# A change to a kernel

A Trainium2 kernel in raw Bass. Each change is traced through the code before it is run; then its result is given, and at the end why.

## The inputs

From the reference program:

~~~python
D_MODEL = 2048
BATCH = 1
SEQ = 256
DEPTH = 1
EPS = 1e-6
SSD_WIDTH = D_MODEL // 2
SSD_HEAD_DIM = 64
SSD_HEADS = SSD_WIDTH // SSD_HEAD_DIM
SSD_GROUPS = 2
SSD_STATE = 128
SSD_CONV = 4
SSD_CHUNK = 128
ATT_WIDTH = D_MODEL - SSD_WIDTH
ATT_HEAD_DIM = 128
ATT_HEADS = ATT_WIDTH // ATT_HEAD_DIM
ATT_KV_HEADS = 4
IDX_HEADS = 16
IDX_HEAD_DIM = 64
IDX_TOPK_MAX = 256
Q_BLOCK = 128
D_FF = 4 * D_MODEL
MIX_WIDTH = SSD_WIDTH + ATT_WIDTH
DT_COL_SCALE = 0.1
N_Z = SSD_WIDTH
N_BC = SSD_GROUPS * SSD_STATE
CONV_CH = SSD_WIDTH + 2 * N_BC
N_DT = SSD_HEADS
N_Q = ATT_HEADS * ATT_HEAD_DIM
N_KV = ATT_KV_HEADS * ATT_HEAD_DIM
N_QI = IDX_HEADS * IDX_HEAD_DIM
N_KI = IDX_HEAD_DIM
N_WI = IDX_HEADS
IN_SIZES = (N_Z, CONV_CH, N_DT, N_Q, N_KV, N_KV, N_QI, N_KI, N_WI)
IN_WIDTH = N_Z + CONV_CH + N_DT + N_Q + 2 * N_KV + N_QI + N_KI + N_WI
N_MIXERS = 4
FOX_HEADS = 16
FOX_HEAD_DIM = D_MODEL // FOX_HEADS
LRU_WIDTH = 2688
LRU_BLOCKS = 16
CONV_WIDTH = 4
LRU_C = 8.0
def setup_inputs(seed=0):
    out = dict(first_inputs(seed))
    for name, value in second_inputs(seed + 1).items():
        if name != "x":
            out[name + "_2"] = value
    return out
def setup_inputs(seed=0):
    import zlib
    import numpy as np
    out = dict(_drawn_inputs(seed))
    spreads = {}
    factors = {'conv_b': 6.945,
     'g_ssd': 12.521,
     'g_q': 8.0,
     'g_k': 8.0,
     'g_kidx': 4.6,
     'g_mlp': 3.274,
     'fox_b_f_2': 24.48,
     'norm_g_2': 8.0}
    for name, (base, spread) in spreads.items():
        noise = np.random.default_rng([zlib.crc32(name.encode()), seed]).standard_normal(out[name].shape)
        drawn = base * np.exp(spread * noise) if base else spread * noise
        out[name] = __import__('jax').numpy.asarray(drawn.astype(out[name].dtype))
    for name, factor in factors.items():
        out[name] = (out[name] * factor).astype(out[name].dtype)
    return out
~~~

## The kernel

This version passes the check below. Parts that the changes do not touch are left out, as marked.

~~~python
from contextlib import ExitStack
import concourse.bass as bass
from concourse import mybir
P = 128
TOK = 256
NT = TOK // P
D = 2048
KT = D // P
EPS = 1e-6
NEG = -1e30
SSD_W, HEADS_S, HD_S, GROUPS, STATE, TAPS = 1024, 16, 64, 2, 128, 4
HPG = HEADS_S // GROUPS
# ... lines 13 to 27 left out
HEADS_F = 16
F = 4 * D
HALF = F // 2
UP = HALF // 512
DOWN = D // 512
HT = HALF // P
# ... lines 34 to 38 left out
SLOTS = HALF // (2 * P)
UNITS = (3, 5, 6, 8, 9, 11, 12)
SUMMED = 2 * len(UNITS)
# ... lines 42 to 52 left out
def hybrid_then_fox(nc, x, g_mix, w_in, conv_w, conv_b, dt_bias, a_log, d_skip, g_ssd, g_q, g_k,
# ... lines 54 to 56 left out
    with ctx:
        def sem(name):
            return ctx.enter_context(nc.semaphore(name))
# ... lines 60 to 87 left out
        def combinations(start, at, which):
            end = start
            for i in which:
                end = summed_blocks(end, at, i)
            return end
        FEW, MORE = range(2), range(2, len(UNITS))
# ... lines 94 to 124 left out
        at = region(at, [("QI", [P, HEADS_I // 2, TOK], F32), ("R", [P, 2, 512], F32)],
                    [("QT", [P, HEADS_A, TOK], F32), ("KTt", [P, KV_A, TOK], F32)])
        at = region(at, [("KI2", [P, NT, 2 * HD_I], F32), ("KIT", [P, TOK], F32), ("SC", [P, 3 * P], F32),
                         ("WK", [P, TOK], F32), ("GT", [P, TOK], F32), ("EQ", [P, TOK], F32),
                         ("CS", [P, TOK], F32), ("M8", [P, 8], F32)],
                    [("Lm", [P, 4, 3 * P], F32), ("V", [P, NT, KV_A * HD], F32)])
        assert combinations(arena, "b", MORE) <= arena + 4 * NT * D
        at = region(arena, [("HB", [P, NT, D], F32)], [("FQ", [P, HEADS_F, TOK], F32)])
        low = region(at, [("hh", [P, HT, TOK], F32R), ("hl", [P, HT, TOK], F32R), ("RB", [P, 2, 512], F32)])
        combinations(low, "g", FEW)
        region(at, [("hh_hl", [P, 2 * HT, TOK], F32)])
        region(at, [("G1", [P, D], F32)])
        at = region(at, [("FK", [P, HEADS_F, TOK], F32)])
        region(at, [("NPf", [P, KT, 2 * HEADS_F], F32R), ("NRf", [P, KT, HEADS_F], F32)])
        low = region(at, [("FV", [P, NT, D], F32), ("PTf", [P, HEADS_F, 3 * P], F32)])
        region(low, [("Lf", [P, 2, 3 * P], F32),
                    ("FS", [P, 10, NT * HEADS_F], F32), ("FB", [P, HEADS_F], F32),
                    ("CT", [HEADS_F, TOK], F32),
                    ("BT", [P, 8, 3 * P], F32), ("Uf", [P, P], F32), ("ONE", [P, P], F32),
                    ("FST", [P, 16], F32), ("RCf", [P, TOK], F32)],
               [("FTT", [2 * HEADS_F, TOK], F32)])
        SM, VB, PR, PC, SQS, DTS, FMm, Um, Vm, MK = (T[n] for n in "SM VB PR PC SQS DTS FMm Um Vm MK".split())
        CB, BM, Y, XD, E, GS, XC, PTm, XDD, ST = (T[n] for n in "CB BM Y XD E GS XC PTm XDD ST".split())
        GR = T["GR"]
        U, Q, K, Z, QI, R, QT, KTt, KI2, KIT = (T[n] for n in "U Q K Z QI R QT KTt KI2 KIT".split())
        SC, WK, GT, EQ, CS, M8, Lm, V = (T[n] for n in "SC WK GT EQ CS M8 Lm V".split())
        HB, FQ, hh, hl, RB, FK, G1, FV, PTf = (T[n] for n in "HB FQ hh hl RB FK G1 FV PTf".split())
        Lf, FS, FB, CT, BT, Uf, ONE = (T[n] for n in "Lf FS FB CT BT Uf ONE".split())
        kept_x = nc.dram_tensor("kept_x", (TOK, D), F32).ap().rearrange("(t p) n -> p t n", p=P)
        kept_turned = nc.dram_tensor("kept_turned", (P, 2 * len(SPILLED), 2, TOK), F32).ap()
        sums = nc.dram_tensor("key_sums", (HEADS_F, TOK), F32).ap()
        FST, G = T["FST"], T["G"]
        narrow = {0: (T["NHm"], T["NRm"], T["NLm"]), 2: (T["NPf"][:, :, 0:HEADS_F], T["NRf"], T["NPf"][:, :, HEADS_F:])}
        NPf = T["NPf"]
        SMT, FTT = T["SMT"], T["FTT"]
        RCm, RCf = T["RCm"], T["RCf"]
        bank = [ctx.enter_context(nc.psum_tensor(f"bank{i}", [P, 512], F32)) for i in range(8)]
        acc = [[bank[0], bank[1]], [bank[2], bank[3]]]
        side = bank[4:8]
        raw_landed = [sem(f"raw_landed{i}") for i in range(4)]
# ... lines 165 to 170 stand in the diff
        x_landed = [sem(f"x_landed{i}") for i in range(8)]
        g_landed = sem("g_landed")
        narrow_landed = sem("narrow_landed")
        narrow_high = sem("narrow_high")
        narrow_low = sem("narrow_low")
        g1_landed = sem("g1_landed")
        vec_landed = sem("vec_landed")
        gs_landed = sem("gs_landed")
        fb_landed = sem("fb_landed")
        sums_stored = sem("sums_stored")
        bias_landed = sem("bias_landed")
        bias_ready = sem("bias_ready")
        x_kept = sem("x_kept")
        x_back = sem("x_back")
        turned_kept = sem("turned_kept")
        turned_back = [sem(f"turned_back{i}") for i in range(2)]
        comb_part = sem("comb_part")
        comb_sums = sem("comb_sums")
        comb_high = sem("comb_high")
        comb_low = sem("comb_low")
        mixed_right = sem("mixed_right")
        mixed_part = sem("mixed_part")
        mixed_sums = sem("mixed_sums")
        mixed_high = sem("mixed_high")
        mixed_low = sem("mixed_low")
        pair_part = sem("pair_part")
        pair_side = sem("pair_side")
        pair_early = sem("pair_early")
        consts_ready = sem("consts_ready")
        pool_order = sem("pool_order")
        dve_order = sem("dve_order")
        act_order = sem("act_order")
        sum_ready = sem("sum_ready")
        ssq_ready = sem("ssq_ready")
        var_ready = sem("var_ready")
        std_ready = sem("std_ready")
        gmix_landed = sem("gmix_landed")
        gains_ready = sem("gains_ready")
        piece_landed = [sem(f"piece_landed{k}") for k in range(KT)]
        piece_high = sem("piece_high")
# ... lines 211 to 252 left out
        B_HALF = UP + 2 * DOWN
        def up_acc(half, n):
            return 2 * n - (1 if half == 0 and n else 0)
        O_DOWN = [up_acc(half, UP) for half in range(2)]
# ... lines 257 to 265 left out
        wide_chunks = ({B_FOX + n for n, (kind, _) in enumerate(FOX) if n and kind in TFORM}
                       | {b0 + half * B_HALF + n for b0 in (B_M1, B_M2) for half in range(2) for n in range(UP)}
                       - narrow_chunks)
        PHASES = {b: (1, 1) for b in narrow_chunks}
        PHASES.update((b, (3, 0)) for b in wide_chunks)
        for b0 in (B_M1, B_M2):
            for half in range(2):
                first = b0 + half * B_HALF + (half == 0)
                lead, rest = ((3, 2), (3, 0)) if half else ((1, 3), (1, 0))
                PHASES.update((b, rest) for b in wide_chunks if first <= b < first + UP)
                PHASES[first, 0] = lead
# ... lines 277 to 328 left out
        def summed_unit(m, half, i):
            return SUMMED * (m // 3) + half * len(UNITS) + i
        def mixed_unit(m, half, c, i):
            return MIXED * (m // 3) + (2 * half + c) * len(UNITS) + i
# ... lines 333 to 336 left out
        def combos(m, i):
            at = "g" if i in FEW else "bx"[m // 3]
            cs, ch, cl = (T[f"{n}{at}{i}"] for n in ("CS", "CH", "CL"))
            tile = 2 * UNITS[i]
# ... lines 341 to 345 left out
        def left(tile, k):
            return P if k == 0 and tile // 2 in UNITS else TOK
        def after_slot(b, s):
            return 4 * b + s + 1
# ... lines 350 to 371 left out
        def bc(ap, n):
            return ap.unsqueeze(2).broadcast_to([P, ap.shape[1], n])
        def heads(ap, n):
            return ap.rearrange("p (h d) -> p h d", d=n)
        def ctr(k):
            return (slice(0, P), slice(P, 3 * P))[k]
        @block.sync
        def _(sp):
            def chunk(w, b, j, k0, col):
                if not (isinstance(b, int) and b == 0):
                    sp.wait_ge(chunk_used, 4 * b + j - 3)
                src = w[k0 * P:(k0 + 4) * P, col].rearrange("(k p) n -> p k n", p=P)
                sp.dma_start(slot(raw, b, j), src).then_inc(raw_landed[j], 16)
            def panel(w, b, k0, col):
                for j in range(4):
                    chunk(w, b, j, k0 + 4 * j, slice(col, col + 512))
            def turned_part(i):
                k0, k1 = SPILLED[i]
                return XHL[:, k0:k1, :, :].bitcast(F32), kept_turned[:, 2 * i:2 * i + 2, :, :]
            def turned_store(i):
                here, there = turned_part(i)
                sp.dma_start(there, here).then_inc(turned_kept, 16)
            def turned_load(m, i):
                if i == 0:
                    sp.wait_ge(turned_kept, 96 * (m // 3 + 1))
                here, there = turned_part(i)
                sp.dma_start(here, there).then_inc(turned_back[i // 3], 16)
            def half_panels(w, b, col, kept={}, after={}):
                for j in range(4):
                    sp.wait_ge(chunk_used, 4 * b + j - 3)
                    c, r = col + 256 * (j // 2), 8 * P * (j % 2)
                    sp.dma_start(slot(raw, b, j).rearrange("p a (c n) -> p (a c) n", n=256),
                                 w[r:r + 8 * P, c:c + 256].rearrange("(k p) n -> p k n", p=P))\
                      .then_inc(raw_landed[j], 16)
                    if j in kept:
                        at = (slice(0, P), kept[j] // 2, slice(1024 * (kept[j] % 2), 1024 * (kept[j] % 2) + 1024))
                        sp.wait_ge(sum_ready, 12)
                        sp.dma_start(kept_x[at], X[at]).then_inc(x_kept, 16)
                    if j in after:
                        after[j]()
# ... lines 412 to 417 stand in the diff
                    b = b0 + half * B_HALF
# ... lines 419 to 425 stand in the diff
                        if half == 0 and n >= 2:
                            turned_store(n - 2)
                    for c in range(2):
                        for i in range(SLOTS):
                            bi, j = b + UP + 4 * c + i // 4, i % 4
                            sp.wait_ge(chunk_used, 4 * bi + j - 3)
                            r = half * HALF + 2 * P * i
                            sp.dma_start(slot(raw, bi, j).rearrange("p (k c) n -> p k (c n)", k=2),
# ... lines 434 to 446 stand in the diff
            def x_part(i, c0, width):
                cols = slice(c0, c0 + width)
                sp.dma_start(X[:, :, cols], x[0].rearrange("(t p) n -> p t n", p=P)[:, :, cols])\
                  .then_inc(x_landed[i], 16)
            x_part(0, 0, 256)
            for k in range(KT):
                sp.dma_start(slot(raw, B_WIN, k // 4)[:, k % 4, :], w_in[0][k * P:(k + 1) * P, C_QI:C_QI + 512])\
                  .then_inc(piece_landed[k], 16)
                if k % 2 == 0 and k < KT - 2:
                    x_part(k // 2 + 1, 128 * k + 256, 256)
            for n in range(1, len(WIN)):
                for j in range(4):
                    chunk(w_in[0], B_WIN + n, j, 4 * j, slice(WIN[n][1], WIN[n][1] + 512))
                    if n == 1 and j == 2:
                        narrow_weights(w_in[0], narrow[0][1], C_KI, W_KW, 0)
                        narrow_weights(w_in[0], narrow[0][1], C_DT, HEADS_S, W_KW)
            for n in range(DOWN):
                panel(w_out[0], B_WOUT + n, 0, 512 * n)
            mlp(w_up[0], w_down[0], B_M1)
            for n, (kind, col) in enumerate(FOX):
                if kind in TFORM and n:
                    half_panels(fox_w_in[0], B_FOX + n, col)
                else:
                    panel(fox_w_in[0], B_FOX + n, 0, col)
                if n == 0:
                    narrow_weights(fox_w_in[0], narrow[2][1], 3 * D, HEADS_F, 0)
            for n in range(DOWN):
                panel(fox_w_out[0], B_FOUT + n, 0, 512 * n)
                if n == 0:
                    sp.dma_start(G1[:, :], norm_g[0, 1].unsqueeze(0).broadcast_to([P, D])).then_inc(g1_landed, 16)
            mlp(mlp_w1[0], mlp_w2[0], B_M2, norm_g[0, 3])
            for t in range(NT):
                for q in range(4):
                    cols = slice(512 * q, 512 * q + 512)
                    sp.wait_ge(x_final, 4 * t + q + 1)
                    sp.dma_start(out[0, t * P:(t + 1) * P, cols], X[:, t, cols]).then_inc(out_stored, 16)
            sp.wait_ge(out_stored, 128)
        def landed(b, j):
            return 16 * b
        def split(b, j):
            return 4 * b + j - 3
        @block.gpsimd
        def _(pool):
            def causal(t):
                pool.memset(t[:, :], 0.0).then_inc(pool_order, 1)
            def causal_select(t):
                for c in (0, 2 * P):
                    last = pool.affine_select(out=t[:, c:c + P], in_=t[:, c:c + P], compare_op=ALU.is_ge,
                                              fill=NEG, base=0, pattern=[[-1, P]], channel_multiplier=1)
                return last
# ... lines 497 to 520 left out
            pool.wait_ge(chunk_used, 4 * B_FOX)
# ... lines 522 to 547 left out
        def _(act):
# ... lines 549 to 559 left out
            def take_quarter(m, q):
                if m == 1:
                    act.wait_ge(chunk_used, 4 * (B_WOUT + DOWN - 1) + q + 1)
# ... lines 563 to 590 left out
            def square_sums(which, q, src):
                act.wait_ge(ssq_ready, 4 * which + q + 1)
                after(act.activation(junk[:, :], src[0], ACT.Square, accum_out=ssq[:, 0, q:q + 1]))
                act.activation(junk[:, :], src[1], ACT.Square, accum_out=ssq[:, 1, q:q + 1]).then_inc(ssq_ready, 1)
            def squares(which, q):
                if which == 2:
                    act.wait_ge(chunk_used, 4 * (B_FOUT + q) + 4)
                    square_sums(which, q, [acc[(O_FOUT + q) % 2][t][:, :] for t in range(NT)])
                else:
                    act.wait_ge(sum_ready, 4 * (which - which // 3) + q + 1)
                    src = HB if which == 4 else X
                    square_sums(which, q, [src[:, t, 512 * q:512 * q + 512] for t in range(NT)])
# ... lines 603 to 612 left out
            def take(kind, o, n, b):
                if kind in ("xbc", "fq", "fk"):
                    return
                act.wait_ge(chunk_used, 4 * b + 4)
# ... lines 617 to 634 left out
            def mlp(b0, o0, u0, which):
                m = 3 if which == 4 else 1
                def pair_slot(b, half, c, s):
                    if s in UNITS:
                        i = UNITS.index(s)
                        n = mixed_unit(m, half, c, i)
# ... lines 641 to 646 left out
                def whole(u, o, b):
                    act.wait_ge(chunk_used, 4 * b + 4)
# ... lines 649 to 651 left out
                def part(u, o, b, j):
                    act.wait_ge(chunk_used, 4 * b + j + 1)
# ... lines 654 to 664 left out
                def hidden(j, half, n, b):
                    if j >= 2:
                        if half == 0 and n == 0:
                            return
                        u, e, wide, tile = up_acc(half, n), 1, False, 4 * n
                    else:
                        n, b = n - 1, b - 1
                        if n < 0:
                            return
                        u, e, wide, tile = up_acc(half, n + 1) - 1, 3, half == 0 and n == 0, 4 * n + 2
                        if wide:
                            tile = 4 * n
                    o, u = o0 + half * O_HALF + u, u0 + half * U_HALF[0] + u
                    if j % 2:
                        high(u, half, tile, wide)
                        if tile // 2 - 1 in UNITS:
                            i = UNITS.index(tile // 2 - 1)
                            act.wait_ge(comb_sums, summed_unit(m, half, i) + 1)
                            for cs, ch, _ in combos(m, i):
                                ins = act.activation(ch, cs, ACT.Copy)
                            ins.then_inc(comb_high, 1)
                    elif wide:
                        whole(u, o, b)
                    else:
                        part(u, o, b, e)
                for half in range(2):
                    b = b0 + half * B_HALF
                    if half:
                        act.wait_ge(pair_part, parts(m, 0, 1) + 5)
                    for n in range(UP):
                        for j in range(4):
                            if n or j >= (2 if half else 3 if which == 1 else 4):
                                hi(b + n, j)
                            if which == 4 and half == 0 and (n, j) in ((1, 2), (2, 0), (2, 2), (3, 0)):
                                squares(3, (2 * n + j // 2) - 3)
                            if n or j:
                                hidden((j - 1) % 4, half, n - (j == 0), b + n - (j == 0))
                    od = o0 + half * O_HALF + O_DOWN[half]
                    for c in range(2):
                        bp = b + UP + 4 * c
                        for s in range(SLOTS):
                            pair_slot(bp, half, c, s)
# ... lines 707 to 713 stand in the diff
                                    act.activation(RB[:, 0, :], acc[od % 2][0][:, :], ACT.Copy)\
                                       .then_inc(acc_freed[od % 2][0], 1)
                            if half and c and s in (2, 4):
                                squares(which, s // 2 - 1)
                            if half and c and which == 1 and s == 15:
                                take_quarter(2, 0)
                                take_quarter(2, 1)
                    if half == 0:
                        hi(b + UP + 8, 0)
                        hi(b + UP + 8, 1)
            def piece(k):
                act.wait_ge(piece_landed[k], 16)
                h, w = (slot(z, B_WIN, k // 4)[:, k % 4, :] for z in (wh, raw))
                act.activation(h, w, ACT.Copy).then_inc(piece_high, 1)
            def first_squares(q):
                act.wait_ge(x_landed[2 * q], 16)
                act.wait_ge(x_landed[2 * q + 1], 16)
                for t in range(NT):
                    ins = act.activation(junk[:, :], X[:, t, 512 * q:512 * q + 512], ACT.Square,
                                         accum_out=ssq[:, t, q:q + 1])
                    if t < NT - 1 or q < 3:
                        after(ins)
                if q == 3:
                    ins.then_inc(ssq_ready, 1)
            act.dma_start(GR[:, :], g_mix[0].rearrange("(k p) -> k p", p=P)).then_inc(gmix_landed, 16)
            wait_full(act, "gmix")
            free(act.activation(gT[:, 0:KT], side_bank("gmix")[:, 0:KT], ACT.Copy), "gmix")
            wait_emptied(act, "gmix")
            for n in range(8):
                if n == 0:
                    piece(0)
                take_pair(0, n)
                if n:
                    piece(2 * n)
                piece(2 * n + 1)
                if n in (2, 4):
                    first_squares(n // 2 - 1)
            hi(B_WIN + 1, 0)
            first_squares(2)
# ... lines 753 to 883 left out
            def fox_part(n, j):
                acc_o = fox_acc(n) + j // 2
                act.wait_ge(chunk_used, 4 * (B_FOX + n) + j + 1)
# ... lines 887 to 920 left out
            def fox_high(n):
                act.wait_ge(chunk_used, 4 * (B_FOUT - 1) + n // 2 + 1)
# ... lines 923 to 988 left out
            for t in range(NT):
                if t == 0:
                    act.wait_ge(norm_tokens, 1)
                else:
                    act.wait_ge(chunk_used, 4 * (B_FOUT + DOWN))
# ... lines 994 to 1022 left out
        def _(dve):
# ... lines 1024 to 1105 left out
            def add_panel(o, b, q, dst, scale=None, first=False):
                dve.wait_ge(chunk_used, 4 * b + 4)
                cols = slice(512 * q, 512 * q + 512)
                for t in range(NT):
                    src = acc[o % 2][t][:, :]
                    if first:
# ... lines 1112 to 1118 left out
            def take(kind, o, n, b):
                dve.wait_ge(chunk_used, 4 * b + 4)
# ... lines 1121 to 1176 left out
            def mlp(b0, o0, u0, dst, m):
# ... lines 1178 to 1202 left out
                def hidden(j, half, n):
# ... lines 1204 to 1213 left out
                    o, u = o0 + half * O_HALF + u, u0 + half * U_HALF[0] + u
                    mixed = tile // 2 - 1 in UNITS
                    if j % 2:
                        low(u, half, tile, wide)
                        if mixed:
                            combos_low(half, UNITS.index(tile // 2 - 1))
                    else:
                        if mixed:
                            i = UNITS.index(tile // 2 - 1)
                            combos_sums(half, i, u - 1)
                            dve.wait_ge(comb_sums, summed_unit(m, half, i) + 1)
                        square(u, o, wide)
                def combos_sums(half, i, u):
                    s0, s1, s2, s3 = (combo(m, i, q)[0] for q in range(4))
                    a11, a21, a12, a22 = (RB[:, k, t * P:(t + 1) * P] for k in range(2) for t in range(2))
                    n = summed_unit(m, half, i)
                    if m == 3 and i >= 2:
                        dve.wait_ge(x_kept, 64)
                        dve.wait_ge(ssq_ready, 17)
                    if half:
                        dve.wait_ge(chunk_used, 4 * (b0 + B_HALF))
                    dve.wait_ge(sq_ready, 2 * u + 2)
                    dve.tensor_tensor(s0, a22, a21, ALU.add).then_inc(comb_part, 1)
                    dve.tensor_tensor(s2, a11, a21, ALU.subtract)
                    dve.wait_ge(comb_part, 2 * n + 1)
                    dve.tensor_tensor(s1, s0, a11, ALU.subtract).then_inc(comb_part, 1)
                    dve.wait_ge(comb_part, 2 * n + 2)
                    dve.tensor_tensor(s3, a12, s1, ALU.subtract).then_inc(comb_sums, 1)
                def combos_low(half, i):
                    dve.wait_ge(comb_high, summed_unit(m, half, i) + 1)
                    for cs, ch, cl in combos(m, i):
                        ins = dve.tensor_tensor(cl, cs, ch.bitcast(F32), ALU.subtract)
                    ins.then_inc(comb_low, 1)
                def pair_slot(b, half, c, s):
                    j = s % 4
                    if s not in UNITS:
                        lo(b + s // 4, j)
                        return
                    i = UNITS.index(s)
# ... lines 1253 to 1259 stand in the diff
                    dve.tensor_tensor(w[1], w[3], w[1], ALU.subtract).then_inc(mixed_right, 1)
                    dve.wait_ge(mixed_right, n + 1)
                    dve.tensor_tensor(ts[:, 2, :], w[0], w[1], ALU.add).then_inc(mixed_part, 1)
                    dve.wait_ge(mixed_part, n + 1)
                    dve.tensor_tensor(ts[:, 0:2, :], slot(raw, b + s // 4, j)[:, 2:4, :],
                                      ts[:, 2:3, :].broadcast_to([P, 2, 512]), ALU.subtract).then_inc(mixed_sums, 1)
                    dve.wait_ge(mixed_sums, n + 1)
                    lo(b + s // 4, j)
                    dve.wait_ge(mixed_high, n + 1)
                    at = i % 2
                    dve.tensor_tensor(TL[at][:, :, :], TS[at][:, :, :], TH[at][:, :, :].bitcast(F32), ALU.subtract)\
                       .then_inc(mixed_low, 1)
                def add(t, c, src, first=False):
                    d = dst[:, t, 512 * c:512 * c + 512]
                    if first:
                        return dve.tensor_scalar(d, src, scale[:, t:t + 1], None, ALU.mult)
                    return dve.scalar_tensor_tensor(out=d, in0=src, scalar=scale[:, t:t + 1], in1=d,
                                                    op0=ALU.mult, op1=ALU.add)
                def products(b, half, c, o):
                    r0, r1 = RB[:, 0, :], RB[:, 1, :]
                    first = m == 3 and half == 0
                    if c:
                        q6, q7, p5 = side[1], side[2], side[3]
                        freed = [(pair_side, 8 * (m // 3) + 4 * half + i + 1) for i in range(4)]
                    else:
                        q6, q7, p5 = acc[o % 2][1], acc[(o + 1) % 2][0], acc[(o + 1) % 2][1]
# ... lines 1286 to 1292 stand in the diff
                        dve.wait_ge(*freed[1])
                        dve.wait_ge(pair_part, n + 1)
                        dve.tensor_tensor(r0, r1, p5[:, :], ALU.add).then_inc(pair_part, 1)
                    def rest():
                        dve.wait_ge(pair_part, n + 2)
                        add(0, q + 1, r0, first).then_inc(pair_part, 1)
                        dve.tensor_tensor(r1, r1, q7[:, :], ALU.add).then_inc(freed[2][0], 1)
                        dve.wait_ge(*freed[2])
                        dve.wait_ge(pair_part, n + 3)
                        dve.tensor_tensor(r0, r1, p5[:, :], ALU.add).then_inc(freed[3][0], 1)
                        dve.wait_ge(*freed[3])
                        add(1, q + 1, r0, first).then_inc(pair_part, 1)
                        if half and c and m == 3:
                            add(1, q, r1).then_inc(pair_part, 1)
                    return upper, rest
                def direct(b, half):
                    n = parts(m, half, 0)
                    dve.wait_ge(chunk_used, 4 * (b + 4))
                    dve.wait_ge(pair_part, n + 4)
                    dve.tensor_tensor(RB[:, 0, :], side[2][:, :], RB[:, 1, :], ALU.add).then_inc(pair_part, 1)
                    add(0, 0, side[0][:, :])
                    add(0, 1, side[1][:, :])
                    add(1, 1, side[3][:, :])
                    dve.wait_ge(pair_part, n + 5)
                    add(1, 0, RB[:, 0, :], m == 3 and half == 0).then_inc(pair_part, 1)
                    dve.wait_ge(pair_part, n + 6)
                    if half:
                        for q in range(2):
                            dve.engine_nop().then_inc(sum_ready, 1)
                def direct_first(o, half):
                    dve.wait_ge(pair_early, 2 * (m // 3) + half + 1)
                    dve.wait_ge(pair_part, parts(m, half, 1) + 4)
                    dve.tensor_tensor(RB[:, 0, :], acc[o % 2][1][:, :], RB[:, 1, :], ALU.add)\
                       .then_inc(acc_freed[o % 2][1], 1)
                    add(0, 2, acc[o % 2][0][:, :]).then_inc(acc_freed[o % 2][0], 1)
                def direct_last(o, half):
                    dve.wait_ge(acc_freed[o % 2][1], o // 2 + 1)
                    add(1, 2, RB[:, 0, :], m == 3).then_inc(pair_part, 1)
                    dve.wait_ge(pair_part, parts(m, half, 1) + 5)
                def direct_second(b, o):
                    dve.wait_ge(chunk_used, 4 * (b + 4))
                    for t in range(NT):
                        add(t, 3, acc[(o + 1) % 2][t][:, :]).then_inc(acc_freed[(o + 1) % 2][t], 1)
                for half in range(2):
                    b, od = b0 + half * B_HALF, o0 + half * O_HALF + O_DOWN[half]
                    for n in range(UP):
# ... lines 1339 to 1343 left out
                    for c in range(2):
                        bp = b + UP + 4 * c
                        for s in range(SLOTS):
                            pair_slot(bp, half, c, s)
                            if c == 0 and s < 3:
                                hidden((s - 1) % 4, half, UP - (s == 0))
                            if half == 0 and c == 0 and m == 3 and s == 7:
                                inverse_square(3, 17)
                            if c and s == 1:
                                direct(b + UP, half)
                            if s == UNITS[-1] + 2:
                                upper, rest = products(bp, half, c, od)
                                upper()
                            if s == UNITS[-1] + (3 if half and c and m == 3 else 2):
# ... lines 1358 to 1363 left out
                    if half == 0:
                        lo(b + UP + 8, 0)
                        direct_first(od + 2, 0)
                        lo(b + UP + 8, 1)
                        direct_second(b + UP + 4, od + 2)
# ... lines 1369 to 1780 left out
            def last_sums(o, add):
                mine = [rstd[:, 5, t:t + 1] for t in range(NT)]
                def summed_up(t, c):
                    if t == NT - 1 and c:
                        dve.wait_ge(chunk_used, 4 * B_END)
# ... lines 1786 to 1876 left out
        def _(pe):
# ... lines 1878 to 1882 left out
            def rows(b, j, o_par, first, last, k0, h=XH, l=XL, tokens=range(NT), used=chunk_used):
                pe.wait_ge(lo_ready, split(b, j))
                for kk in range(4):
                    for t in tokens:
# ... lines 1887 to 1889 left out
                        pe.matmul(o, sh, mh, start=first and kk == 0, stop=False)
                        pe.matmul(o, sh, ml, start=False, stop=False)
                        mm = pe.matmul(o, sl, mh, start=False, stop=last and kk == 3)
                if used is not None:
                    mm.then_inc(used, 1)
            def cols(b, j, o_par, first, last, k0):
                pe.wait_ge(lo_ready, split(b, j))
                for kk in range(4):
                    mm = k_tile(b, j, kk, o_par, first and kk == 0, last and kk == 3, k0 + kk)
                mm.then_inc(chunk_used, 1)
            def half_cols(b, o, back=0):
                for j in range(4):
# ... lines 1902 to 1917 left out
                    mm.then_inc(chunk_used, 1)
                    yield j
            def k_tile(b, j, kk, o_par, first, last, k):
                for f in range(4):
# ... lines 1922 to 1924 left out
                    pe.matmul(o, sh, mh, start=first and f % 2 == 0, stop=False, skip_group_check=True)
                    pe.matmul(o, sh, ml, start=False, stop=False, skip_group_check=True)
                    mm = pe.matmul(o, sl, mh, start=False, stop=last, skip_group_check=True)
# ... lines 1928 to 1934 left out
            def opening_panel():
# ... lines 1936 to 1940 left out
                for k in range(KT):
# ... lines 1942 to 1947 left out
                    if k % 4 == 3:
                        mm.then_inc(chunk_used, 1)
# ... lines 1950 to 1985 left out
            def normed_panel(m, b, o):
# ... lines 1987 to 1996 left out
                for k in range(KT):
# ... lines 1998 to 2004 left out
                    if k % 4 == 3:
                        mm.then_inc(chunk_used, 1)
                    if k == 1:
                        pe.wait_ge(sum_ready, 4 * (m - 1) + 2)
                        for n in (2, 3):
                            turn_token(m, n, 1)
                    elif k % 4 == 1 and k < 12:
                        turn_quarter(m, k // 4 + 1)
            def panel(form, b, o, plan={}, slot=0):
                acc_wait(o)
                for j in range(4):
                    if form is cols:
                        cols(b, j, o % 2, j == 0, j == 3, 4 * j)
                    else:
                        rows(b, j, o % 2, j == 0, j == 3, 4 * j)
                    side_work(plan, slot + j)
            def three(bk, a, w, first=False, last=False):
                pe.matmul(bk[:, :], a[0], w[0], start=first, stop=False)
                pe.matmul(bk[:, :], a[0], w[1], start=False, stop=False)
                return pe.matmul(bk[:, :], a[1], w[0], start=False, stop=last)
            def eight(b, s, banks, early=None):
                j = s % 4
                pe.wait_ge(lo_ready, split(b + s // 4, j))
                order = [(k, t, c) for k in range(2) for t in range(NT) for c in range(2)]
                if early is not None:
                    order.sort(key=lambda at: at[2])
                for n, (k, t, c) in enumerate(order):
                    a = [z[:, 2 * s + k, t * P:(t + 1) * P] for z in (hh, hl)]
                    mm = three(banks[2 * t + c], a, [slot(z, b + s // 4, j)[:, 2 * k + c, :] for z in (wh, wl)],
                               s == 0 and k == 0, s == SLOTS - 1 and k == 1)
                    if early is not None and n == 3:
                        mm.then_inc(early, 1)
                mm.then_inc(chunk_used, 1)
            def seven(m, b, half, c, s, banks, sums):
                j, i = s % 4, UNITS.index(s)
                n, first, last = summed_unit(m, half, i), i == 0, s == UNITS[-1]
                w11, w_right, w21, w22 = ([slot(z, b + s // 4, j)[:, q, :] for z in (wh, wl)] for q in range(4))
                t4, t1, t2 = ([th, tl] for _, th, tl in mixes(i))
                s1, s2, s3, s4 = (combo(m, i, q)[1:] for q in range(4))
                a11, a12 = ([z[:, 2 * s + k, 0:P] for z in (hh, hl)] for k in range(2))
                a22 = [z[:, 2 * s + 1, P:2 * P] for z in (hh, hl)]
                p1, q6, q7, p5 = sums
                pe.wait_ge(lo_ready, split(b + s // 4, j))
                three(p1, a11, w11, first, last)
# ... lines 2049 to 2059 stand in the diff
                    for n in range(UP):
                        if half == 0 and n == 0 and m == 3:
                            normed_panel(m, b, o)
                        elif half == 0 and n == 0:
                            first_panel(cols, m, b, o)
                        else:
                            for j in half_cols(b + n, o + up_acc(half, n),
                                               48 * (m // 3 + 1) if half and n == 0 else 0):
                                pass
                    od = o + O_DOWN[half]
                    for c in range(2):
                        bp = b + UP + 4 * c
                        sums = [acc[od % 2][0], acc[od % 2][1], acc[(od + 1) % 2][0], acc[(od + 1) % 2][1]]
                        banks = side
                        if c:
                            sums, banks = side, [acc[(od + 2 + i % 2) % 2][i // 2] for i in range(4)]
                        for s in range(SLOTS):
                            if c == 0:
                                pe.wait_ge(hl_ready, 2 * (u + (s if half else up_acc(half, s // 2 + 1))) + 2)
                            if s == 0 and half:
                                pe.wait_ge(pair_part, parts(m, 0, 1) + 4)
                            if s == (0 if c else UNITS[0]):
                                acc_wait(od + 2 * c)
                                acc_wait(od + 2 * c + 1)
                            if c and s == UNITS[0]:
                                pe.wait_ge(pair_part, parts(m, 0, 0) + 6)
                            if s in UNITS:
                                seven(m, bp, half, c, s, banks, sums)
                            elif not (half and c and s >= SLOTS - 2):
                                eight(bp, s, banks, pair_early if c and s == SLOTS - 1 else None)
                            if half and c and m == 1 and s == 13:
                                pe.wait_ge(pair_side, 8)
                                turn_quarter(2, 0)
                last_slots(m, bp, banks)
            def last_slots(m, b, banks):
                def blocks(s, t, c):
                    for k in range(2):
                        a = [z[:, 2 * s + k, t * P:(t + 1) * P] for z in (hh, hl)]
                        mm = three(banks[2 * t + c], a, [slot(z, b + s // 4, s % 4)[:, 2 * k + c, :] for z in (wh, wl)],
                                   False, s == SLOTS - 1 and k == 1)
                    return mm
                for n, (s1, c1) in enumerate([(s, c) for c in range(2) for s in (SLOTS - 2, SLOTS - 1)] if m == 1 else []):
# ... lines 2102 to 2105 left out
                    if c1:
                        mm.then_inc(chunk_used, 1)
# ... lines 2108 to 2111 left out
                for t, c in [(t, c) for t in range(NT) for c in range(2)] if m == 3 else []:
                    for s in (SLOTS - 2, SLOTS - 1):
# ... lines 2114 to 2116 left out
                        if t and c:
                            mm.then_inc(chunk_used, 1)
# ... lines 2119 to 2158 left out
            def fill(name):
# ... lines 2160 to 2268 left out
                else:
                    pe.wait_ge(step["lf_ready"], 1)
                    pe.wait_ge(consts_ready, 4)
                    first, second = FS[:, 7, 0:HEADS_F], FS[:, 7, HEADS_F:]
                    pe.matmul(bk[0:HEADS_F, 0:P], first, Uf[:, :], start=True, stop=True)
                    pe.matmul(bk[0:HEADS_F, P:TOK], first, ONE[:, :], start=True, stop=False)
# ... lines 2275 to 2320 left out
            for t in range(NT):
                for j in (2, 3):
# ... lines 2323 to 2326 left out
                    rows(B_FOUT + n, j, (O_FOUT + n) % 2, False, j == 3, 4 * j, tokens=[t],
                         used=chunk_used if t else norm_tokens if j == 3 else None)
# ... lines 2329 to 2346 left out
~~~

## The check

Each version is built for the chip and then run in the instruction-level simulator with its race detector on. The run must end, and the outputs must be finite and agree with the reference within bounds. A version can fail by a data race, a semaphore race, a deadlock, NaN or inf, wrong values, a read of memory that it has not written, or a refusal by the build. The simulator fills memory that was never written with NaN and refuses most reads of bytes that still belong to an earlier tile.

## Change 1, to the kernel above

~~~diff
--- before.py
+++ after.py
@@ -165,6 +165,7 @@
         hi_ready = sem("hi_ready")
         lo_ready = sem("lo_ready")
         chunk_used = sem("chunk_used")
+        unit_done = sem("unit_done")
         acc_freed = [[sem(f"acc_freed{p}{b}") for b in range(2)] for p in range(2)]
         side_full = [sem(f"side_full{i}") for i in range(4)]
         side_free = [sem(f"side_free{i}") for i in range(4)]
@@ -412,6 +413,10 @@
             def narrow_weights(w, dst, col, width, n0):
                 sp.dma_start(dst[:, :, n0:n0 + width], w[:, col:col + width].rearrange("(k p) n -> p k n", p=P))\
                   .then_inc(narrow_landed, 16)
+            def kept_back(m):
+                sp.wait_ge(unit_done, mixed_unit(m, 0, 2, 0))
+                for q in range(3, 6):
+                    turned_load(m, q)
             def mlp(w_a, w_b, b0, last_gain=None):
                 m = 3 if last_gain is not None else 1
                 for half in range(2):
@@ -419,7 +424,7 @@
                     if half == 0:
                         panel(w_a, b, 0, half * HALF)
                     else:
-                        half_panels(w_a, b, half * HALF, after={0: lambda: [turned_load(m, q) for q in range(3, 6)]})
+                        half_panels(w_a, b, half * HALF, after={0: lambda: kept_back(m)})
                     for n in range(1, UP):
                         kept = {1: {1: 0, 3: 1}, 2: {1: 2, 3: 3}} if half == 0 and last_gain is not None else {}
                         half_panels(w_a, b + n, half * HALF + 512 * n, kept.get(n, {}))
@@ -434,13 +439,14 @@
                                          w_b[r:r + 2 * P, PAIR * c:PAIR * c + PAIR].rearrange("(k p) n -> p k n", p=P))\
                               .then_inc(raw_landed[j], 16)
                             if half == 0 and c and i == 15:
+                                sp.wait_ge(unit_done, mixed_unit(m, 0, 1, len(UNITS) - 1))
                                 for q in range(3):
                                     turned_load(m, q)
                             if half and c and last_gain is not None and i == 1:
                                 sp.dma_start(G[:, :], last_gain.unsqueeze(0).broadcast_to([P, D])).then_inc(g_landed, 16)
                     if half and last_gain is not None:
                         sp.wait_ge(x_kept, 64)
-                        sp.wait_ge(chunk_used, after_slot(b + UP + 4, UNITS[-1]))
+                        sp.wait_ge(unit_done, mixed_unit(m, half, 1, len(UNITS)))
                         for i in range(4):
                             at = (slice(0, P), i // 2, slice(1024 * (i % 2), 1024 * (i % 2) + 1024))
                             sp.dma_start(X[at], kept_x[at]).then_inc(x_back, 16)
@@ -707,7 +713,7 @@
                             if c == 0 and s < 3:
                                 hidden((s - 1) % 4, half, UP - (s == 0), b + UP - (s == 0))
                             if s == UNITS[-1] + 2:
-                                act.wait_ge(chunk_used, after_slot(bp, UNITS[-1]))
+                                act.wait_ge(unit_done, mixed_unit(which, half, c, len(UNITS)))
                                 if c:
                                     act.activation(RB[:, 0, :], side[0][:, :], ACT.Copy).then_inc(pair_side, 1)
                                 else:
@@ -1253,7 +1259,10 @@
                     n = mixed_unit(m, half, c, i)
                     w = [slot(raw, b + s // 4, j)[:, q, :] for q in range(4)]
                     dve.wait_ge(raw_landed[j], landed(b + s // 4, j))
-                    dve.wait_ge(chunk_used, after_slot(b, UNITS[i - 2]) if i >= 2 else 4 * b)
+                    if i >= 2:
+                        dve.wait_ge(unit_done, n - 1)
+                    else:
+                        dve.wait_ge(chunk_used, 4 * b)
                     if half == 0 and c == 0 and i == 0:
                         dve.wait_ge(turned_kept, 96 * (m // 3 + 1))
                     ts = TS[i % 2]
@@ -1286,7 +1295,7 @@
                         freed = [(acc_freed[(o + i // 2) % 2][i % 2], (o + i // 2) // 2 + 1) for i in range(4)]
                     n, q = parts(m, half, c), 2 * c
                     def upper():
-                        dve.wait_ge(chunk_used, after_slot(b, UNITS[-1]))
+                        dve.wait_ge(unit_done, mixed_unit(m, half, c, len(UNITS)))
                         dve.wait_ge(*freed[0])
                         dve.tensor_tensor(r1, q6[:, :], r0, ALU.add).then_inc(freed[1][0], 1)
                         add(0, q, r0, first).then_inc(pair_part, 1)
@@ -2049,11 +2058,11 @@
                 three(banks[0], a12, w21)
                 pe.wait_ge(comb_low, n + 1)
                 three(banks[1], s4, w22)
-                three(q7, s3, w_right, first, last)
+                three(q7, s3, w_right, first, last).then_inc(chunk_used, 1)
                 pe.wait_ge(mixed_low, mixed_unit(m, half, c, i) + 1)
                 three(p5, s1, t1, first, last)
                 three(q6, s2, t2, first, last)
-                three(banks[2], a22, t4).then_inc(chunk_used, 1)
+                three(banks[2], a22, t4).then_inc(unit_done, 1)
             def mlp(m, b0, o0, u0):
                 for half in range(2):
                     b, o, u = b0 + half * B_HALF, o0 + half * O_HALF, u0 + half * U_HALF[0]
~~~

### Trace

1. The hunks in order.
 - 165: new semaphore `unit_done`.
 - 412: new `kept_back(m)` on the sync queue: a wait on `unit_done`, then `turned_load` of parts 3 to 5 into XHL.
 - 419: the half 1 `after` hook calls `kept_back(m)`.
 - 434: an added `unit_done` wait before `turned_load` of parts 0 to 2; the reload of X from `kept_x` waits `unit_done` instead of `chunk_used`.
 - 707: ScalarE's copy of the first sum bank into RB waits `unit_done`.
 - 1253: VectorE's wait before it writes TS for i >= 2.
 - 1286: `upper()` waits `unit_done` before it reads q6 and p5.
 - 2049: in `seven`, the `chunk_used` increment moves up to the q7 group; the `banks[2]` group increments `unit_done`.

2. Counts. `mixed_unit(m, half, c, i)` is `MIXED * (m // 3) + (2 * half + c) * len(UNITS) + i`, with seven units. TensorE calls `seven` for every s in UNITS, per half and per c, so 28 increments per mlp and 56 in all. MIXED is in a part left out, but `dve.wait_ge(mixed_sums, n + 1)` with one increment per unit already fixes it: were it not 28, m = 3 would wait for a count that the increments reach at another unit. After unit n, `unit_done` is n + 1. Only TensorE increments it, and the Trainium skill's TensorE page says matmuls complete in program order, so each value names one unit.

3. What remains unread when `chunk_used` rises early? After `three(q7, s3, w_right, first, last).then_inc(chunk_used, 1)` the groups are `three(p5, s1, t1, ...)`, `three(q6, s2, t2, ...)`, `three(banks[2], a22, t4)`. The weight operands t1, t2, t4 come from `mixes(i)`, the TH and TL tiles, not from `slot(wh, ...)` or `slot(wl, ...)`. w11, w21, w22 and w_right are all used at or before q7. So wh and wl of the slot are free. `three` returns its last matmul, which carries the increment.

4. Is raw still read by VectorE or ScalarE when the early increment lets the sync queue refill it? VectorE reads `slot(raw, b + s // 4, j)[:, 2:4, :]` into TS, then `dve.wait_ge(mixed_sums, n + 1)`, then `lo(b + s // 4, j)`. TensorE starts the unit with `pe.wait_ge(lo_ready, split(...))`, so the low halves, and the TS sums before them, are complete. The high halves feed the low ones. After that the TL subtraction reads only TS and TH. The raw refill for slot s + 4 is therefore safe before TL is finished. The chain closes at the `lo_ready` wait.

5. TS, TH and TL reuse. VectorE's new wait is `unit_done` >= n - 1 for i >= 2. Unit i writes TS[i % 2], last used by unit n - 2, whose completion makes the count n - 1. For m = 1, half 0, c = 0: i = 2 (slot 6) waits 1, unit 0 at slot 3; i = 4 (slot 9) waits 3, unit 2; i = 6 (slot 12) waits 5, unit 4 at slot 9. For m = 3, half 1, c = 1, i = 6: n = 55, waits 54, unit 53 done. All right.
 TH is written by ScalarE (its lines are left out); its reads of TS need `mixed_sums`, incremented after this wait, and `dve.wait_ge(mixed_high, n + 1)` then orders TL.
 For i = 0 and 1, `chunk_used >= 4 * b` needs the previous pass's slot 15 complete, or the up panels; slot 15 follows slot 12's last matmul in TensorE order, so the early increment of slot 12 does not weaken it.

6. Does the replaced wait also guard the raw or wl slot? `raw_landed[j]` is waited on just before, and the load of slot s is issued after `chunk_used` reaches slot s - 4. In slot 6 that is slot 2. The guard stands independently of the unit wait.

7. Reload of XHL at half 0, c = 1, i = 15. The chunk wait is 4 * bi + 3 - 3 with bi the fourth block: slots 0 to 11 counted. Slot 11 is unit index 5, whose count may now come early. The new wait is `mixed_unit(m, 0, 1, 6)` = 13 for m = 1, which is reached when unit 12 (index 5 of c = 1) has finished. That restores exactly the old point. Unit index 6 uses TS[0], TH[0], TL[0]; is it disturbed by parts 0 to 2? The layout is left out, but the guarantee is unchanged from before, slot 11 inclusive, so the new version neither adds nor removes a race.

8. Parts 3 to 5: `half_panels(...)` at j = 0 waits 4 * (b0 + 16) - 3, B_HALF being 8 + 8 = 16, so slot 12 of c = 1 counted. Slot 12 is unit index 6, and its count may be early; `kept_back` waits `mixed_unit(m, 0, 2, 0)` = 14 (42 for m = 3), all units of half 0. The hook runs after the j = 0 load. Its m is the one local to the sync `mlp`. The old guarantee is again restored.

9. Could these waits stall the sync queue for ever? At i = 15 the load of slot 15 has been issued, and unit 5 needs slots up to 11 only. In `kept_back` unit 6 needs slot 12, issued long before. Neither unit needs a later DMA. The wait for 56 before the X reload comes after all loads of half 1, c = 1. No cycle.

10. X reload: the combination tiles "x" lie over X for m = 3 and are read by s1 and s2 after the early increment of slot 12. `mixed_unit(3, 1, 1, 7)` = 28 + 21 + 7 = 56 is reached only with the last unit's `banks[2]` group, after p5 and q6. Closed.

11. ScalarE passes `which`, not m, to `mixed_unit`. It is 4 or 1; 4 // 3 is 1 and 1 // 3 is 0, the same as m = 3 and m = 1. For which = 4, half 0, c = 0: 28 + 7 = 35, the seventh unit of that pass. The read of p1 follows the last write of p1. At s = 14 ScalarE has already issued the TH work of slot 12, so the wait does not block its own producer.

12. VectorE's `upper()` has m, half and c from `products` and the enclosing `mlp`. It reads q6 and later p5, both written after the early increment; the wait for the full seven units covers them. q7 was written earlier still. This is the bank pair where a stale `chunk_used` wait would have collided, and it was converted. At s = 14 TL of slot 12 has been issued on the same queue, so no deadlock.

13. Other `chunk_used` waits that might land on a unit slot. In c = 0 and c = 1 the sync loads guard the slot's raw, wh and wl, closed by steps 3 and 4. `direct` and `direct_second` use 4 * (b + 4), after slot 15. `combos_sums` in half 1 waits 4 * (b0 + B_HALF), slot 15 again, before rewriting CS, CH, CL. The load of G at i = 1 of c = 1 waits 4 * bi - 2, slot 13 of c = 0, past unit 6. FOX panel `4 * b + 4` waits are later. The narrow FOX weights go after j = 3, which waits 4 * B_FOX. In each case but those sync loads a later slot's increment implies the unit's tail.

14. One more semaphore: 256 exist per core and the total cannot be formed from the printed lines. Roughly a hundred are visible, so one more is not a plain overflow. No operand or tile shape changes.

15. Weighing: the riskiest new access is the refill and rewriting that the early `chunk_used` permits while p5, q6 and `banks[2]` still run. Slot buffers close by step 3 and step 4, mixed tiles by `dve.wait_ge(unit_done, n - 1)`, sum banks by the waits for seven units, XHL and X by 13, 14 and 56. No fault is found; residual doubt rests on left-out lines 641 to 646 and on unseen overlays. The forecast is a pass.

Verdict before the run: it passes the check (chance of passing: 88 in 100).

### Result

The version passed the check.

## Why change 1 passed

A near version failed with a data race:

~~~text
RaceCondition: Single-core race (core 0)
WRITE(XHL_72) without proper synchronization with prior op READ(TH1_65) which is PE instruction #3979, but this WRITE is only synchronized with PE instructions through #3970. The current op is SDMA packets on HWDGE queue of SP (qSPDynamicHW) engines 0,1,2,3,4,5,6,7,8,9,10,11,12,13,14,15 (#152 on engine 0).
Prior Instruction I-11881 :  PE Matmult out=[dt.float32@bank1_set:[[512, 128], [1, 512]]] in=[dt.float32r@TH1_65_set:[[1536, 128], [1, 512]], dt.float32r@hl_138_set+6016:[[8192, 128], [1, 128]]] start_tensor_calc=False stop_tensor_calc=False tile_size=(128, 128) tile_position=(0, 0)  update:S[unit_done]++1
[cut]
~~~

From that version to this one:

~~~diff
--- before.py
+++ after.py
@@ -414,4 +414,8 @@
                 sp.dma_start(dst[:, :, n0:n0 + width], w[:, col:col + width].rearrange("(k p) n -> p k n", p=P))\
                   .then_inc(narrow_landed, 16)
+            def kept_back(m):
+                sp.wait_ge(unit_done, mixed_unit(m, 0, 2, 0))
+                for q in range(3, 6):
+                    turned_load(m, q)
             def mlp(w_a, w_b, b0, last_gain=None):
                 m = 3 if last_gain is not None else 1
@@ -421,5 +425,5 @@
                         panel(w_a, b, 0, half * HALF)
                     else:
-                        half_panels(w_a, b, half * HALF, after={0: lambda: [turned_load(m, q) for q in range(3, 6)]})
+                        half_panels(w_a, b, half * HALF, after={0: lambda: kept_back(m)})
                     for n in range(1, UP):
                         kept = {1: {1: 0, 3: 1}, 2: {1: 2, 3: 3}} if half == 0 and last_gain is not None else {}
@@ -436,4 +440,5 @@
                               .then_inc(raw_landed[j], 16)
                             if half == 0 and c and i == 15:
+                                sp.wait_ge(unit_done, mixed_unit(m, 0, 1, len(UNITS) - 1))
                                 for q in range(3):
                                     turned_load(m, q)
~~~

The easiest place to break was the reload of XHL in half 0. Moving the `chunk_used` increment to the q7 group frees the weight slot while `p5`, `q6` and `banks[2]` still read the TH and TL tiles. At `i == 15` the load's own wait, `4 * bi + j - 3`, covers slots 0 to 11, and slot 11 is unit index 5. The line that keeps it right is `sp.wait_ge(unit_done, mixed_unit(m, 0, 1, len(UNITS) - 1))`: 13 for m = 1 and 41 for m = 3, met only when unit index 5 has finished its `banks[2]` group.

The near version lacks that line. Its message names WRITE(XHL_72) against READ(TH1_65) by PE instruction #3979, which updates `unit_done`. The offset 6016 is 23 * 256 + 128, so tile 23, the `a22` of slot 11, and TH1 is its odd tile. The write is ordered only through #3970; the nine matmuls after it are the three groups that follow q7. The rule, from the code and message: a count raised before the last read of a buffer cannot release that buffer. The overlay of XHL on TH1 comes from the message; the layout is left out.

On a chip. No chip run of this version is shown, and a pass in the simulator leaves that open.

The trace in hindsight. The forecast was right. Step 7 decided it: slot 11 "may now come early", and the added wait of 13 restores the old point. The near version's message confirms that this wait is needed, and shows TH1 under XHL. Step 7's open question was about unit index 6 and its TS[0], TH[0] and TL[0], which the message does not name; there only the pass speaks, since the race detector reported nothing.

Step 14 is false in "Roughly a hundred are visible": the printed declarations, lists multiplied out and `unit_done` included, come to 83. The verdict does not depend on it.

Step 11's claim that ScalarE "has already issued the TH work of slot 12" rests on left-out lines of `pair_slot`; the pass shows no deadlock there. Step 8's wait, 14 or 42, recounts correctly; dropping it alone is not run.

To carry over. When a completion increment is moved ahead of the last matmuls of a unit, list every wait on that semaphore, including DMA loads whose slot wait also released an overlaid buffer, and check that each buffer still read by the later matmuls is released by the later count or by a later slot's increment.
